# A change to a kernel

A Trainium2 kernel in raw Bass. Each change is traced through the code before it is run; then its result is given, and at the end why.

## The inputs

From the reference program:

~~~python
D_MODEL = 1024
BATCH = 1
SEQ = 256
DEPTH = 1
HEAD_DIM = 64
MOBA_HEADS = 8
SB_HEADS = 8
MOBA_WIDTH = MOBA_HEADS * HEAD_DIM
SB_WIDTH = SB_HEADS * HEAD_DIM
MOBA_BLOCK = 256
MOBA_TOPK = 3
MOBA_Q_CHUNK = 16
SB_Q_BLOCK = 128
MEM_TOKENS = 256
X_HEADS = 4
X_HEAD_DIM = 128
X_WIDTH = X_HEADS * X_HEAD_DIM
D_FF = 4 * D_MODEL
IN_COLS = 3 * MOBA_WIDTH + 3 * SB_WIDTH + 2 * D_MODEL
RMS_EPS = 1e-6
NEG = -1e30
kernel_name = "hybrid_moba_stickbreak_gated_block"
_drawn_inputs = setup_inputs
def setup_inputs(seed: int = 0) -> dict:
    key = jax.random.key(seed)
    ks = jax.random.split(key, 20)
    def w(k, shape, fan_in):
        return jax.random.normal(k, shape, jnp.float32) * (fan_in ** -0.5)
    def gain(k, shape):
        return 1.0 + 0.02 * jax.random.normal(k, shape, jnp.float32)
    L = DEPTH
    return {
        "x": jax.random.normal(ks[0], (BATCH, SEQ, D_MODEL), jnp.float32),
        "mem": jax.random.normal(ks[1], (BATCH, MEM_TOKENS, D_MODEL), jnp.float32),
        "g_mix": gain(ks[2], (L, D_MODEL)),
        "w_in": w(ks[3], (L, D_MODEL, IN_COLS), D_MODEL),
        "w_br_moba": w(ks[4], (L, MOBA_WIDTH, D_MODEL), MOBA_WIDTH),
        "w_br_sb": w(ks[5], (L, SB_WIDTH, D_MODEL), SB_WIDTH),
        "w_out": w(ks[6], (L, D_MODEL, D_MODEL), D_MODEL),
        "g_cross": gain(ks[7], (L, D_MODEL)),
        "g_mem": gain(ks[8], (L, D_MODEL)),
        "w_xq": w(ks[9], (L, D_MODEL, X_WIDTH), D_MODEL),
        "w_xkv": w(ks[10], (L, D_MODEL, 2 * X_WIDTH), D_MODEL),
        "w_xo": w(ks[11], (L, X_WIDTH, D_MODEL), X_WIDTH),
        "g_mlp": gain(ks[12], (L, D_MODEL)),
        "w_up": w(ks[13], (L, D_MODEL, D_FF), D_MODEL),
        "w_down": w(ks[14], (L, D_FF, D_MODEL), D_FF),
        "g_final": gain(ks[15], (D_MODEL,)),
    }
def setup_inputs(seed=0):
    import zlib
    import numpy as np
    out = dict(_drawn_inputs(seed))
    spreads = {}
    factors = {'g_mix': 5.273, 'g_cross': 8.0, 'g_mem': 8.0, 'g_mlp': 9.989, 'g_final': 8.056}
    for name, (base, spread) in spreads.items():
        noise = np.random.default_rng([zlib.crc32(name.encode()), seed]).standard_normal(out[name].shape)
        drawn = base * np.exp(spread * noise) if base else spread * noise
        out[name] = __import__('jax').numpy.asarray(drawn.astype(out[name].dtype))
    for name, factor in factors.items():
        out[name] = (out[name] * factor).astype(out[name].dtype)
    return out
~~~

## The kernel

This version passes the check below. Parts that the changes do not touch are left out, as marked.

~~~python
import concourse.bass as bass
from concourse import mybir
from contextlib import ExitStack
P = 128
def weight_chunks(width, xw, d, ff):
    qkv, at = 3 * width, {}
    cols = [("w_in", 0, 8, base + 256 * j, 256) for base in (0, qkv) for j in range(4)]
    cols += [("w_in", 4 * j, 4, base, 512) for base in (2 * width, qkv + 2 * width) for j in range(2)]
    at["gate"] = len(cols)
    cols += [("w_in", 0, 8, 2 * qkv + 256 * j, 256) for j in range(2 * d // 256)]
    mem_k = [("w_xkv", 0, 8, 256 * j, 256) for j in range(2)]
    mem_v = [("w_xkv", 4 * j, 4, xw, 512) for j in range(2)]
    at["mem_k0"] = len(cols)
    cols += [mem_k[0]]
    at["branch"] = len(cols)
    cols += [(w, 0, 4, 512 * n, 512) for n in range(2) for w in ("w_br_moba", "w_br_sb")]
    at["out"] = len(cols)
    cols += [("w_out", 2 * j, 2, 0, 1024) for j in range(4)]
    at["mem_k1"], at["mem_v0"], at["xq"], at["mem_v1"] = (len(cols) + j for j in (0, 1, 2, 4))
    cols += [mem_k[1], mem_v[0]] + [("w_xq", 0, 8, 256 * j, 256) for j in range(2)] + [mem_v[1]]
    at["xo"] = len(cols)
    cols += [("w_xo", 2 * j, 2, 0, 1024) for j in range(2)]
    at["up"] = len(cols)
    pairs = ff // 256
    up = [("w_up", 0, 8, 256 * i, 256) for i in range(pairs)]
# ... lines 26 to 31 left out
def hybrid_layer(nc, x, xT, mem, memT, gains, g_final, weights, ff, out):
    fp32, f32r = mybir.dt.float32, mybir.dt.float32r
    ACT, ALU = mybir.ActivationFunctionType, mybir.AluOpType
    AX = mybir.AxisListType.X
    SEQ, D = x.shape[1], x.shape[2]
    TOK = SEQ // P
    KT = D // P
    HEADS, DH = 8, 64
    WIDTH = HEADS * DH
    XH, XDH = 4, 128
    XW = XH * XDH
    RING, RAW = 4, 6
    CH = 2048
    PAIRS = ff // (2 * P)
    EPS, NEG = 1e-6, -1e30
# ... lines 47 to 49 left out
    MK = [at_chunk["mem_k0"], at_chunk["mem_k1"]]
    MV = [at_chunk["mem_v0"], at_chunk["mem_v1"]]
    LOOP0 = UP0 + 3
    LAST = len(chunks) - 1
    BODY = 12
    PEEL = (LAST - LOOP0) % BODY
    LOOP0 += PEEL
    ITERS = (LAST - LOOP0) // BODY
    assert (BODY % RING, BODY % RAW, PEEL % 4) == (0, 0, 0) and LAST == UP0 + 2 * PAIRS - 1
    PIECES = [(0, 0, 2), (0, 2, 4), (0, 4, 6), (0, 6, 8), (1, 0, 4), (1, 4, 8), (2, 0, 4), (2, 4, 8)]
    PIECE_NO = {0: 1, 1: 2, 2: 3, 4: 4, 6: 5}
    ctx = ExitStack()
    with ctx:
        at = [(nc.sbuf_base + 31) // 32 * 32]
        def place(name, shape, dt=fp32, over=None):
            size = 4
            for s in shape[1:]:
                size *= s
            offset = at[0] if over is None else over
            t = nc.alloc_sbuf_tensor_at(name, shape, dt, offset=offset)
            if over is None:
                at[0] += (size + 31) // 32 * 32
            return t, offset
        def sb(name, shape, dt=fp32, over=None):
            return place(name, shape, dt, over)[0]
        def sem(name):
            return ctx.enter_context(nc.semaphore(name))
        raw, o = place("raw", [P, RAW, CH])
        w_lo = sb("w_lo", [P, RAW, CH], f32r, over=o)
        w_hi = sb("w_hi", [P, RING, CH], f32r)
        res = sb("res", [P, TOK, D])
        hT_hi = sb("hT_hi", [P, KT, SEQ], f32r)
        hT_lo = sb("hT_lo", [P, KT, SEQ], f32r)
        mT_hi = sb("mT_hi", [P, KT, SEQ], f32r)
        mT_lo = sb("mT_lo", [P, KT, SEQ], f32r)
        qkT, o = place("qkT", [P, 16, SEQ])
        xT_raw = sb("xT_raw", [P, KT, SEQ], over=o + 8192)
        mixT_hi = sb("mixT_hi", [P, KT, SEQ], f32r, over=o)
        mixT_lo = sb("mixT_lo", [P, KT, SEQ], f32r, over=o + 8192)
        xqT = sb("xqT", [P, XH, SEQ], over=o)
        v_tok, o = place("v_tok", [P, TOK, 2 * WIDTH])
        mkT = sb("mkT", [P, XH, SEQ], over=o)
        mv_tok = sb("mv_tok", [P, TOK, XW], over=o + 4096)
        gfin = sb("gfin", [P, D], over=o)
        gateT, o = place("gateT", [P, 16, SEQ])
        xs = sb("xs", [P, TOK, D], over=o)
        memT_raw = sb("memT_raw", [P, KT, SEQ], over=o)
        mem_tok = sb("mem_tok", [P, TOK, D], over=o + 8192)
        aT_hi = sb("aT_hi", [P, 8, SEQ], f32r)
        aT_lo = sb("aT_lo", [P, 8, SEQ], f32r)
        alibi, o = place("alibi", [P, HEADS, SEQ])
        mo_u = sb("mo_u", [P, 2, 384])
        mo_pT = sb("mo_pT", [P, 2, 384])
        sb_aT = sb("sb_aT", [P, 2, 384])
        sb_t = sb("sb_t", [P, 384])
        sb_sp = sb("sb_sp", [P, 2, 384])
        gated_a = sb("gated_a", [P, 2, 512], over=o)
        gated_b = sb("gated_b", [P, 2, 512], over=o + 4096)
        x_p = sb("x_p", [P, XH, 512], over=o)
        x_pT = sb("x_pT", [P, XH, 512], over=o + 8192)
        relu = sb("relu", [P, 2, 512], over=o)
        relu2 = sb("relu2", [P, 2, 512], over=o + 4096)
        ident = sb("ident", [P, P])
        neg_tri = sb("neg_tri", [P, P])
        neg_ones = sb("neg_ones", [P, P])
        ident_r = sb("ident_r", [P, P], f32r)
        future_r = sb("future_r", [P, 2, P], f32r)
        gT = sb("gT", [P, 32])
        rstd_diag = sb("rstd_diag", [P, SEQ])
        rstd_row = sb("rstd_row", [P, 2, SEQ])
        mem_row = sb("mem_row", [P, 2, SEQ])
        half = sb("half", [P, 2])
        stat = sb("stat", [P, 5, 2])
# ... lines 123 to 133 left out
        x_rsum = sb("x_rsum", [P, XH, 2])
        assert at[0] <= nc.sbuf_usable_end
        X, MEM, X1, X2, X3 = range(5)
        G_MIX, G_CROSS, G_MEM, G_MLP = range(0, 32, 8)
        bank = [ctx.enter_context(nc.psum_tensor(f"bank{i}", [P, 512], fp32))[:, :] for i in range(8)]
        MO_S, MO_PT, SB_Z, MO_O, SB_O = 2, 3, (4, 5), 6, 7
        V_BANKS, MV_BANKS, X_S = ((0, 1), (6, 7)), (5, 2), (0, 1, 3, 6)
        X_ROW_BANK, MEM_ROW_BANK = 7, 3
        x_in = [sem(f"x_in{t}") for t in range(TOK)]
        xT_in = [sem(f"xT_in{q}") for q in range(4)]
        piece_in = [sem(f"piece_in{i}") for i in range(len(PIECES))]
        piece_hi, piece_lo = sem("piece_hi"), sem("piece_lo")
        diag_ready, row_done, row_ready = sem("diag_ready"), sem("row_done"), sem("row_ready")
        gains_in, memT_in, mem_in, gfin_in = sem("gains_in"), sem("memT_in"), sem("mem_in"), sem("gfin_in")
        raw_in = [sem(f"raw_in{s}") for s in range(RAW)]
        stored = sem("stored")
        ident_ready, masks_ready, alibi_ready = sem("ident_ready"), sem("masks_ready"), sem("alibi_ready")
        pool_step, dve_step = sem("pool_step"), sem("dve_step")
        w_hi_ready, w_lo_ready, w_used = sem("w_hi_ready"), sem("w_lo_ready"), sem("w_used")
        half_ready, sumsq_act, sumsq_dve = sem("half_ready"), sem("sumsq_act"), sem("sumsq_dve")
        rstd_ready = sem("rstd_ready")
        NAMES = {X: "x", MEM: "mem", X1: "x1", X2: "x2"}
        transposed = {n: sem(f"{NAMES[n]}_transposed") for n in (X1, X2)}
        hi_done = {n: sem(f"{s}_hi_done") for n, s in NAMES.items()}
        lo_done = {n: sem(f"{s}_lo_done") for n, s in NAMES.items()}
        qk_evac, v_evac, gate_evac = sem("qk_evac"), sem("v_evac"), sem("gate_evac")
        mo_s, mo_biased, mo_exp, mo_normed = sem("mo_s"), sem("mo_biased"), sem("mo_exp"), sem("mo_normed")
        mo_t, mo_pt, mo_av = sem("mo_t"), sem("mo_pt"), sem("mo_av")
        sb_z, sb_abs, sb_e, sb_ln = sem("sb_z"), sem("sb_abs"), sem("sb_e"), sem("sb_ln")
        sb_raw, sb_c = sem("sb_raw"), sem("sb_c")
        sb_exp, sb_av = sem("sb_exp"), sem("sb_av")
        att_hi, att_lo = sem("att_hi"), sem("att_lo")
        sig_ready = sem("sig_ready")
        mixed, mix_hi, mix_lo = sem("mixed"), sem("mix_hi"), sem("mix_lo")
        x1_ready, x2_ready = sem("x1_ready"), sem("x2_ready")
        mk_evac, mv_evac, xq_evac = sem("mk_evac"), sem("mv_evac"), sem("xq_evac")
# ... lines 170 to 177 left out
            def load(c, slot, used=None):
                if used is not None:
                    sp.wait_ge(w_used, used)
                sp.dma_start(raw[:, slot, :], weights[bass.ds(c, 1), :, :].rearrange("c p n -> (c p) n"))\
                    .then_inc(raw_in[slot], 16)
            def load_piece(i):
                c, k0, k1 = PIECES[i]
                cols = slice(k0 * 256, k1 * 256)
                sp.dma_start(raw[:, c, cols], weights[c, :, cols]).then_inc(raw_in[c] if k1 == KT else piece_in[i], 16)
# ... lines 187 to 216 left out
        def _(pool):
            steps = [0]
            def step(ins):
                steps[0] += 1
                ins.then_inc(pool_step, 1)
                pool.wait_ge(pool_step, steps[0])
            nc.gpsimd.memset(half[:, :], -0.5).then_inc(half_ready, 1)
            step(nc.gpsimd.memset(ident[:, :], 0.0))
            nc.gpsimd.affine_select(out=ident[:, :], in_=ident[:, :], compare_op=ALU.not_equal, fill=1.0, base=0,
                                    pattern=[[-1, P]], channel_multiplier=1).then_inc(ident_ready, 1)
            def rsqrt(n, t0=0, t1=TOK):
                step(nc.gpsimd.tensor_scalar(var[:, n, t0:t1], stat[:, n, t0:t1], 1.0 / D, EPS, ALU.mult, ALU.add))
                nc.gpsimd.tensor_tensor(rstd[:, n, t0:t1], var[:, n, t0:t1], half[:, t0:t1], ALU.pow)\
                    .then_inc(rstd_ready, 1)
            pool.wait_ge(half_ready, 1)
            pool.wait_ge(sumsq_act, 1)
            pool.wait_ge(sumsq_dve, 1)
            rsqrt(X)
            step(nc.gpsimd.memset(neg_ones[:, :], -1.0))
            nc.gpsimd.affine_select(out=neg_tri[:, :], in_=neg_ones[:, :], compare_op=ALU.is_ge, fill=0.0, base=0,
                                    pattern=[[-1, P]], channel_multiplier=1).then_inc(masks_ready, 1)
            step(nc.gpsimd.memset(future_r[:, :, :].bitcast(fp32), 0.0))
            step(nc.gpsimd.affine_select(out=future_r[:, :, :], in_=future_r[:, :, :].bitcast(fp32),
                                         compare_op=ALU.is_gt, fill=NEG, base=0, pattern=[[0, 2], [1, P]],
                                         channel_multiplier=-1))
            nc.gpsimd.tensor_copy(ident_r[:, :], ident[:, :]).then_inc(masks_ready, 1)
            step(nc.gpsimd.iota(alibi[:, 0, :], pattern=[[1, SEQ]], base=-P, channel_multiplier=-1,
                                allow_small_or_imprecise_dtypes=True))
            for h in range(HEADS - 1, -1, -1):
                step(nc.gpsimd.tensor_scalar(alibi[:, h, :], alibi[:, 0, :], 2.0 ** (-8.0 * (h + 1) / HEADS), 0.0,
# ... lines 247 to 253 left out
            pool.wait_ge(sumsq_dve, 3)
            rsqrt(X1)
            for t in range(TOK):
                pool.wait_ge(sumsq_act, 2 * t + 3)
                step(nc.gpsimd.tensor_scalar(var[:, X3, t:t + 1], x3_ms[:, t, 0:1], x3_ms[:, t, 1:2], EPS, ALU.add,
                                             ALU.add))
                nc.gpsimd.tensor_tensor(rstd[:, X3, t:t + 1], var[:, X3, t:t + 1], half[:, 0:1], ALU.pow)\
                    .then_inc(rstd_ready, 1)
        T_BANKS = {X1: (0, 1, 6, 7), X2: (0, 1, 7, 4)}
        def t_tile(n, k):
            return bank[T_BANKS[n][k // 2]][:, SEQ * (k % 2):SEQ * (k % 2) + SEQ]
        def bank_full(k):
            return (k // 2 + 1) * 2
        def flat(t):
            return t.rearrange("p b t -> p (b t)")
        @block.scalar
        def _(act):
            copy = nc.scalar.activation
            nc.scalar.preload_act_table_set("natural_log_exp_and_others")
            act.dma_start(gT[:, :], gains[:, :]).then_inc(gains_in, 16)
            def split_hi(slot, rslot, arrived, used):
                act.wait_ge(raw_in[rslot], arrived)
                if used is not None:
                    act.wait_ge(w_used, used)
                copy(w_hi[:, slot, :], raw[:, rslot, :], ACT.Copy).then_inc(w_hi_ready, 1)
            def split(c):
                split_hi(c % RING, c % RAW, 16 * (c // RAW + 1), c - RING + 1 if c >= RING else None)
            def high_T(n, k, dst, g):
                act.wait_ge(transposed[n], bank_full(k))
                copy(dst[:, k, :], t_tile(n, k), ACT.Copy, scale=gT[:, g + k:g + k + 1]).then_inc(hi_done[n], 1)
            def high_in(n, k, dst, whole, g):
                copy(dst[:, k, :], whole[:, k, :], ACT.Copy, scale=gT[:, g + k:g + k + 1])\
                    .then_inc(hi_done[n], 1)
            def split_piece(i):
                c, k0, k1 = PIECES[i]
                cols = slice(k0 * 256, k1 * 256)
                act.wait_ge(raw_in[c] if k1 == KT else piece_in[i], 16)
                copy(w_hi[:, c, cols], raw[:, c, cols], ACT.Copy)\
                    .then_inc(w_hi_ready if k1 == KT else piece_hi, 1)
# ... lines 293 to 301 left out
            act.wait_ge(x_in[0], 16)
            copy(xs[:, 0, :], res[:, 0, :], ACT.Square, accum_out=stat[:, X, 0:1]).then_inc(sumsq_act, 1)
            for c in range(4, 12):
                split(c)
            act.wait_ge(rstd_ready, 1)
            def v_out(b):
                act.wait_ge(w_used, 10 + 2 * b)
                for t in range(TOK):
                    copy(v_tok[:, t, b * WIDTH:(b + 1) * WIDTH], bank[V_BANKS[b][t]][:, :], ACT.Copy,
                         scale=rstd[:, X, t:t + 1]).then_inc(v_evac, 1)
            def att_high(p):
                act.wait_ge(mo_av, 2 * p + 2)
                copy(aT_hi[:, p, :], bank[MO_O][:, 0:SEQ], ACT.Copy).then_inc(att_hi, 1)
                act.wait_ge(sb_av, 2 * p + 2)
                copy(aT_hi[:, 4 + p, :], bank[SB_O][:, 0:SEQ], ACT.Copy).then_inc(att_hi, 1)
            def softplus_exp(h):
                act.wait_ge(sb_z, h + 1)
                if h:
                    act.wait_ge(sb_raw, h)
                copy(sb_t[:, :], bank[SB_Z[h % 2]][:, 0:384], ACT.Abs).then_inc(sb_abs, 1)
                act.wait_ge(sb_abs, h + 1)
                copy(sb_t[:, :], sb_t[:, :], ACT.Exp, scale=-1.0).then_inc(sb_e, 1)
                act.wait_ge(sb_e, h + 1)
                copy(sb_t[:, :], sb_t[:, :], ACT.Ln, bias=1.0).then_inc(sb_ln, 1)
                act.wait_ge(mo_biased, h + 1)
                for q, (a, b) in enumerate(((0, 128), (128, 384))):
                    last = copy(mo_u[:, h % 2, a:b], mo_u[:, h % 2, a:b], ACT.Exp, bias=mo_nmax[:, q:q + 1],
                                accum_out=mo_sum[:, q:q + 1])
                last.then_inc(mo_exp, 1)
            act.wait_ge(memT_in, 16)
            split(12)
            softplus_exp(0)
            v_out(0)
            split(13)
            for k in range(KT):
                high_in(MEM, k, mT_hi, memT_raw, G_MEM)
# ... lines 338 to 341 left out
            for h in range(HEADS):
                act.wait_ge(sb_c, h + 1)
                if h >= 2:
                    act.wait_ge(sb_av, h - 1)
                copy(sb_aT[:, h % 2, :], bank[SB_Z[h % 2]][:, 0:384], ACT.Exp).then_inc(sb_exp, 1)
                if h + 1 < HEADS:
                    softplus_exp(h + 1)
# ... lines 349 to 352 left out
            for n in range(2):
                for b in range(2):
                    s = gateT[:, 8 * b + 4 * n:8 * b + 4 * n + 4, :]
                    copy(s, s, ACT.Sigmoid).then_inc(sig_ready, 1)
                if n == 0:
                    split(24)
            for j in range(4):
                act.wait_ge(mixed, j + 1)
                copy(flat(mixT_hi[:, 2 * j:2 * j + 2, :]), gated_a[:, j % 2, :], ACT.Copy).then_inc(mix_hi, 1)
                if j == 1:
                    split(25)
                    split(26)
            nc.scalar.preload_act_table_set("natural_log_exp_and_others")
            for c in range(27, 32):
                split(c)
            for k in range(KT):
                high_T(X1, k, hT_hi, G_CROSS)
            split(32)
            split(33)
            for j in range(2):
                act.wait_ge(w_used, XQ0 + j + 1)
                copy(flat(xqT[:, 2 * j:2 * j + 2, :]), bank[(7, 4)[j]][:, :], ACT.Copy).then_inc(xq_evac, 1)
                if j == 0:
                    split(34)
# ... lines 377 to 390 left out
            for p in range(2):
                act.wait_ge(x_av, 2 * p + 2)
                copy(flat(aT_hi[:, 2 * p:2 * p + 2, :]), bank[p][:, :], ACT.Copy).then_inc(xo_hi, 1)
            split(37)
            split(38)
# ... lines 396 to 398 left out
            def square_relu(b, used, relu_free, mine):
                act.wait_ge(w_used, used)
                if relu_free is not None:
                    act.wait_ge(u_sq, relu_free)
                copy(relu[:, b, :], bank[b][:, :], ACT.Relu).then_inc(u_relu, 1)
                act.wait_ge(u_relu, mine)
                copy(flat(aT_hi[:, 4 + 2 * b:6 + 2 * b, :]), relu[:, b, :], ACT.Square).then_inc(u_hi, 1)
            square_relu(0, UP0 + 1, None, 1)
            square_relu(1, UP0 + 2, None, 2)
            def mlp_steps(first, n, i=0):
                for c in range(first, first + n, 2):
                    for d in (c + 1, c + 2):
                        split_hi(d % RING, d % RAW, 16 * (BODY // RAW) * i + 16 * (d // RAW + 1),
                                 BODY * i + (d - RING + 1))
                    u = (c - UP0 + 1) // 2
                    square_relu(u % 2, BODY * i + (c + 1), BODY // 2 * i + (u - 1), BODY // 2 * i + (u + 1))
# ... lines 415 to 423 left out
            act.wait_ge(rstd_ready, 5)
            copy(xs[:, 1, D // 2:D], xs[:, 1, D // 2:D], ACT.Copy, scale=rstd[:, X3, 1:2]).then_inc(fin_act, 1)
        @block.vector
        def _(dve):
            steps = [0]
            def step(ins):
                steps[0] += 1
                ins.then_inc(dve_step, 1)
                dve.wait_ge(dve_step, steps[0])
            sub = ALU.subtract
            def low(dst, whole, high):
                return nc.vector.tensor_tensor(dst, whole, high.bitcast(fp32), sub)
            def split_lo(slot, rslot, hi):
                dve.wait_ge(w_hi_ready, hi)
                low(w_lo[:, rslot, :], raw[:, rslot, :], w_hi[:, slot, :]).then_inc(w_lo_ready, 1)
            def split(c):
                split_lo(c % RING, c % RAW, c + 1)
            def low_T(n, k, hi, lo, g):
                dve.wait_ge(hi_done[n], bank_full(k))
                nc.vector.scalar_tensor_tensor(lo[:, k, :], t_tile(n, k), gT[:, g + k:g + k + 1],
                                               hi[:, k, :].bitcast(fp32), ALU.mult, sub).then_inc(lo_done[n], 1)
            def sum_squares(scratch, src, n, t):
                return nc.vector.tensor_tensor_reduce(out=scratch, in0=src, in1=src, scale=1.0, scalar=0.0,
                                                      op0=ALU.mult, op1=ALU.add, accum_out=stat[:, n, t:t + 1])
            def low_in(n, k, hi, lo, whole, g):
                dve.wait_ge(hi_done[n], k + 1)
                nc.vector.scalar_tensor_tensor(lo[:, k, :], whole[:, k, :], gT[:, g + k:g + k + 1],
                                               hi[:, k, :].bitcast(fp32), ALU.mult, sub).then_inc(lo_done[n], 1)
            def split_piece(i):
                c, k0, k1 = PIECES[i]
                cols = slice(k0 * 256, k1 * 256)
                dve.wait_ge(*((w_hi_ready, c + 1) if k1 == KT else (piece_hi, PIECE_NO[i])))
                low(w_lo[:, c, cols], raw[:, c, cols], w_hi[:, c, cols])\
                    .then_inc(w_lo_ready if k1 == KT else piece_lo, 1)
            def diagonal(n, rows):
                dve.wait_ge(rstd_ready, rows)
                for t in range(TOK):
                    last = nc.vector.tensor_scalar(rstd_diag[:, t * P:(t + 1) * P], ident[:, :], rstd[:, n, t:t + 1],
                                                   -1.0, ALU.mult, ALU.mult)
                last.then_inc(diag_ready, 1)
            def spread(dst, b, rows):
                dve.wait_ge(row_done, rows)
                for j in range(2):
                    last = nc.vector.tensor_copy(dst[:, j, :], bank[b][:, 0:SEQ])
                last.then_inc(row_ready, 1)
            dve.wait_ge(gains_in, 16)
            for q in range(4):
                for k in (2 * q, 2 * q + 1):
                    low_in(X, k, hT_hi, hT_lo, xT_raw, G_MIX)
                split_piece(q)
            for i in range(4, len(PIECES)):
                split_piece(i)
# ... lines 476 to 493 left out
            def att_low(p):
                for b, o in enumerate((MO_O, SB_O)):
                    dve.wait_ge(att_hi, 2 * p + b + 1)
                    low(aT_lo[:, 4 * b + p, :], bank[o][:, 0:SEQ], aT_hi[:, 4 * b + p, :]).then_inc(att_lo, 1)
            def scores(h):
                dve.wait_ge(mo_s, h + 1)
                if h >= 2:
                    dve.wait_ge(mo_t, h - 1)
                for q, (a, b, c) in enumerate(((0, 128, 128), (128, 384, 0))):
                    last = nc.vector.tensor_tensor_reduce(out=mo_u[:, h % 2, a:b], in0=bank[MO_S][:, a:b],
                                                          in1=alibi[:, h, c:SEQ], scale=1.0, scalar=-3e38,
                                                          op0=ALU.add, op1=ALU.max, accum_out=mo_max[:, q:q + 1])
                step(last)
                nc.vector.tensor_scalar(mo_nmax[:, :], mo_max[:, :], -1.0, None, ALU.mult).then_inc(mo_biased, 1)
                dve.wait_ge(sb_ln, h + 1)
                if h >= 2:
                    dve.wait_ge(sb_c, h - 1)
                nc.vector.scalar_tensor_tensor(sb_sp[:, h % 2, :], bank[SB_Z[h % 2]][:, 0:384], 0.0, sb_t[:, :],
                                               ALU.max, ALU.add).then_inc(sb_raw, 1)
                dve.wait_ge(mo_exp, h + 1)
                step(nc.vector.reciprocal(mo_rsum[:, :], mo_sum[:, :]))
                for q, (a, b) in enumerate(((0, 128), (128, 384))):
                    last = nc.vector.tensor_scalar(mo_u[:, h % 2, a:b], mo_u[:, h % 2, a:b], mo_rsum[:, q:q + 1], None,
                                                   ALU.mult)
                last.then_inc(mo_normed, 1)
            dve.wait_ge(alibi_ready, HEADS)
            scores(0)
            diagonal(MEM, 2)
            split(13)
            spread(mem_row, MEM_ROW_BANK, 2)
            for k in range(KT):
                low_in(MEM, k, mT_hi, mT_lo, memT_raw, G_MEM)
# ... lines 526 to 542 left out
            def mem_k_out(i, b):
                dve.wait_ge(row_ready, 2)
                dve.wait_ge(w_used, MK[i] + 1)
                nc.vector.tensor_tensor(flat(mkT[:, 2 * i:2 * i + 2, :]), bank[b][:, :], flat(mem_row[:, :, :]),
                                        ALU.mult).then_inc(mk_evac, 1)
# ... lines 548 to 570 left out
            def wait_tile(t, c, n, used):
                i = 2 * t + c
                dve.wait_ge(*((tile_done, 3 * n + i + 1) if i < 3 else (w_used, used)))
            def add_residual(n, used, banks, done):
                for t in range(TOK):
                    for c in range(2):
                        wait_tile(t, c, n, used)
                        s = res[:, t, 512 * c:512 * c + 512]
                        last = nc.vector.tensor_tensor(s, bank[banks[2 * t + c]][:, :], s, ALU.add)
                    last.then_inc(done, 1)
# ... lines 581 to 591 left out
            dve.wait_ge(rstd_ready, 3)
            step(nc.vector.tensor_scalar(x_scale[:, :], rstd[:, X1, :], XDH ** -0.5, None, ALU.mult))
            for h in range(XH):
                dve.wait_ge(x_s, h + 1)
                step(nc.vector.tensor_reduce(x_max[:, h, :], bank[X_S[h]][:, :].rearrange("p (t k) -> p t k", t=TOK),
                                             axis=AX, op=ALU.max))
                nc.vector.scalar_tensor_tensor(x_bias[:, h, :], x_max[:, h, :], -1.0, x_scale[:, :], ALU.mult,
                                               ALU.mult).then_inc(x_biased, 1)
            for h in range(XH):
                dve.wait_ge(x_exp, h + 1)
                step(nc.vector.reciprocal(x_rsum[:, h, :], x_sum[:, h, :]))
                for t in range(TOK):
                    s = x_p[:, h, SEQ * t:SEQ * t + SEQ]
                    last = nc.vector.tensor_scalar(s, s, x_rsum[:, h, t:t + 1], None, ALU.mult)
                last.then_inc(x_normed, 1)
            for h in range(XH):
                dve.wait_ge(x_t, h + 1)
                nc.vector.tensor_copy(x_pT[:, h, :], bank[(7, 4)[h % 2]][:, :]).then_inc(x_pt, 1)
            split(34)
            split(35)
            for p in range(2):
                dve.wait_ge(xo_hi, p + 1)
                low(flat(aT_lo[:, 2 * p:2 * p + 2, :]), bank[p][:, :], flat(aT_hi[:, 2 * p:2 * p + 2, :]))\
                    .then_inc(xo_lo, 1)
            split(36)
            split(37)
            add_residual(1, XO0 + 2, (2, 3, 5, 6), x2_ready)
            for k in range(KT):
                low_T(X2, k, hT_hi, hT_lo, G_MLP)
            split(38)
            split(39)
            for t in range(TOK):
                last = sum_squares(xs[:, t, :], res[:, t, :], X2, t)
            step(last)
            step(nc.vector.tensor_scalar(var[:, X2, :], stat[:, X2, :], 1.0 / D, EPS, ALU.mult, ALU.add))
            step(nc.vector.reciprocal(rstd[:, X2, :], var[:, X2, :]))
            def square_low(b, n):
                dve.wait_ge(u_relu, n)
                nc.vector.tensor_tensor(relu2[:, b, :], relu[:, b, :], relu[:, b, :], ALU.mult).then_inc(u_sq, 1)
                dve.wait_ge(u_sq, n)
                dve.wait_ge(u_hi, n)
                low(flat(aT_lo[:, 4 + 2 * b:6 + 2 * b, :]), relu2[:, b, :], flat(aT_hi[:, 4 + 2 * b:6 + 2 * b, :]))\
                    .then_inc(u_lo, 1)
            square_low(0, 1)
            square_low(1, 2)
            def mlp_steps(first, n, i=0):
                for c in range(first, first + n, 2):
                    for d in (c + 1, c + 2):
                        split_lo(d % RING, d % RAW, BODY * i + (d + 1))
                    u = (c - UP0 + 1) // 2
                    square_low(u % 2, BODY // 2 * i + (u + 1))
# ... lines 643 to 645 left out
            def x3(t, c):
                wait_tile(t, c, 2, LAST + 1)
                s = res[:, t, 512 * c:512 * c + 512]
                nc.vector.scalar_tensor_tensor(s, bank[(2, 3, 5, 6)[2 * t + c]][:, :], rstd[:, X2, t:t + 1], s,
                                               ALU.mult, ALU.add).then_inc(x3_ready, 1)
            def gain(t, c):
                s = slice(512 * c, 512 * c + 512)
                dve.wait_ge(x3_ready, TOK * t + c + 1)
                nc.vector.tensor_tensor(xs[:, t, s], res[:, t, s], gfin[:, s], ALU.mult).then_inc(gained, 1)
            def normed(t, cols):
                dve.wait_ge(gained, 2 * t + 2)
                dve.wait_ge(rstd_ready, 4 + t)
                nc.vector.tensor_scalar(xs[:, t, cols], xs[:, t, cols], rstd[:, X3, t:t + 1], None, ALU.mult)\
                    .then_inc(fin, 1)
# ... lines 660 to 668 left out
        def _(pe):
            mm, tr = nc.tensor.matmul, nc.tensor.transpose
            def weights_T(c, xh, xl, k0, nk, outs, used, kt_wait=None, between=None):
                cols = CH // nk
                if used is not None:
                    pe.wait_ge(w_lo_ready, used)
                order = [(k, m) for m in range(len(outs)) for k in range(nk)]
                if kt_wait:
                    order = [(k, m) for k in range(nk) for m in range(len(outs))]
                for k, m in order:
                    if kt_wait and m == 0:
                        kt_wait(k)
                    if between and (k, m) == (0, 1):
                        between()
                    at_ = k * cols + m * P
                    wh, wl = w_hi[:, c % RING, at_:at_ + P], w_lo[:, c % RAW, at_:at_ + P]
                    first = k == 0 and (m == 0 or not kt_wait)
                    for n, (w, v) in enumerate(((wh, xh), (wh, xl), (wl, xh))):
                        last = mm(outs[m], w, v[:, k0 + k, :], start=first and n == 0, stop=k == nk - 1 and n == 2,
                                  skip_group_check=bool(kt_wait))
                last.then_inc(w_used, 1)
            def weights_move(chunk, xh, xl, k0, nk, outs, used, start, stop, tiles=False, between=None):
                cols = CH // nk
                wh, wl = w_hi[:, chunk % RING, :], w_lo[:, chunk % RAW, :]
                pe.wait_ge(w_lo_ready, used)
                for t in range(TOK):
                    if between and t == 1:
                        between()
                    for cs in ([[0], [1]] if tiles else [range(cols // 512)]):
                        for k in range(nk):
                            sh, sl = xh[:, k0 + k, t * P:(t + 1) * P], xl[:, k0 + k, t * P:(t + 1) * P]
                            for n, (s, w) in enumerate(((sh, wh), (sh, wl), (sl, wh))):
                                for c in cs:
                                    last = mm(outs[t][c], s, w[:, k * cols + 512 * c:k * cols + 512 * c + 512],
                                              start=start and k == 0 and n == 0, stop=stop and k == nk - 1 and n == 2)
                        if tiles and (t, cs) != (TOK - 1, [1]):
                            last.then_inc(tile_done, 1)
                last.then_inc(w_used, 1)
            def halves(b):
                return [bank[b][:, 0:SEQ], bank[b][:, SEQ:2 * SEQ]]
            def transpose_stream(n, src, ready):
                for t in range(TOK):
                    pe.wait_ge(ready, t + 1)
                    for k in range(KT):
                        last = tr(t_tile(n, k)[:, t * P:(t + 1) * P], src[:, t, k * P:(k + 1) * P], ident[:, :])
                        if t == TOK - 1:
                            last.then_inc(transposed[n], 1)
            def chunk0_tile(k):
                pe.wait_ge(lo_done[X], k + 1)
                if k % 2 == 0:
                    pe.wait_ge(*((piece_lo, k // 2 + 1) if k < 6 else (w_lo_ready, 1)))
            def halved_tile(c):
                def wait(k):
                    if k % 4 == 0:
                        pe.wait_ge(*((piece_lo, 3 + c) if k == 0 else (w_lo_ready, c + 1)))
                return wait
            def spread_rstd(b, n):
                pe.wait_ge(masks_ready, 1)
                pe.wait_ge(diag_ready, n)
                mm(bank[b][:, 0:SEQ], neg_ones[:, :], rstd_diag[:, :], start=True, stop=True).then_inc(row_done, 1)
            for c in range(8):
                if c == X_ROW_BANK:
# ... lines 731 to 734 left out
            def scores(h):
                r = slice(DH * (h % 2), DH * (h % 2) + DH)
                q, k = qkT[r, h // 2, :], qkT[r, 4 + h // 2, :]
                s = bank[MO_S]
                if h:
                    pe.wait_ge(mo_biased, h)
                mm(s[:, 0:128], q[:, 0:P], k[:, 0:P], start=True, stop=True)
                mm(s[:, 128:384], q[:, P:SEQ], k, start=True, stop=True).then_inc(mo_s, 1)
                q, k = qkT[r, 8 + h // 2, :], qkT[r, 12 + h // 2, :]
                z = bank[SB_Z[h % 2]]
                if h >= 2:
                    pe.wait_ge(sb_exp, h - 1)
                mm(z[:, 0:256], k[:, 0:P], q, start=True, stop=False, skip_group_check=True)
                mm(z[:, 256:384], k[:, P:SEQ], q[:, P:SEQ], start=False, stop=False, skip_group_check=True)
                if h == 0:
                    pe.wait_ge(masks_ready, 2)
                mm(z[:, 0:384].rearrange("p (b q) -> p b q", b=3)[:, 0:3:2, :], ident_r[:, :], future_r[:, :, :],
                   start=False, stop=False, skip_group_check=True).then_inc(sb_z, 1)
            for c in range(8, 12):
                b, j = divmod(c - 8, 2)
# ... lines 755 to 763 left out
            for h in range(HEADS):
# ... lines 765 to 770 left out
                for m in range(2):
                    for kk in range(KT):
                        a = kk * 256 + m * P
                        wh, wl = w_hi[:, c % RING, a:a + P], w_lo[:, c % RAW, a:a + P]
                        for n, (w, v) in enumerate(((wh, hT_hi), (wh, hT_lo), (wl, hT_hi))):
                            last = mm(halves(h % 2)[m], w, v[:, kk, :], start=kk == 0 and n == 0,
                                      stop=kk == KT - 1 and n == 2)
                    if m == 0:
                        z, sp_ = bank[SB_Z[h % 2]], sb_sp[:, h % 2, :]
                        pe.wait_ge(sb_raw, h + 1)
                        mm(z[:, 0:256], neg_tri[:, :], sp_[:, 0:256], start=False, stop=False, skip_group_check=True)
                        mm(z[:, 128:256], neg_ones[:, :], sp_[:, 256:384], start=False, stop=False,
                           skip_group_check=True)
                        mm(z[:, 256:384], neg_tri[:, :], sp_[:, 256:384], start=False, stop=True,
                           skip_group_check=True).then_inc(sb_c, 1)
                        pe.wait_ge(mo_normed, h + 1)
                        if h:
                            pe.wait_ge(mo_pt, h)
                        else:
                            pe.wait_ge(row_ready, 2)
# ... lines 791 to 802 left out
                for b, (o, a_, done) in enumerate(((bank[MO_O], mo_pT, mo_av), (bank[SB_O], sb_aT, sb_av))):
# ... lines 804 to 808 left out
                    mm(o[r, 128:256], v_tok[:, 1, v0:v0 + DH], a_[:, 256:384], start=False, stop=True)\
                        .then_inc(done, 1)
            pe.wait_ge(lo_done[MEM], KT)
            weights_T(MK[0], mT_hi, mT_lo, 0, KT, halves(3), MK[0] + 1)
            pe.wait_ge(gate_evac, 8)
# ... lines 814 to 834 left out
            weights_move(MV[0], mT_hi, mT_lo, 0, 4, mv_out, MV[0] + 1, True, False)
            pe.wait_ge(lo_done[X1], KT)
            pe.wait_ge(mk_evac, 2)
            def cross_scores(p):
                pe.wait_ge(xq_evac, p + 1)
                for h in (2 * p, 2 * p + 1):
                    for t in range(TOK):
                        last = mm(bank[X_S[h]][:, SEQ * t:SEQ * t + SEQ], xqT[:, h, t * P:(t + 1) * P], mkT[:, h, :],
                                  start=True, stop=True)
                    last.then_inc(x_s, 1)
# ... lines 845 to 869 left out
            transpose_stream(X2, res, x2_ready)
            def up(u, i=0, kt_wait=None):
                if u >= 2:
                    pe.wait_ge(u_relu, BODY // 2 * i + (u - 1))
                c = UP0 + max(2 * u - 1, 0)
                weights_T(c, hT_hi, hT_lo, 0, KT, halves(u % 2), BODY * i + (c + 1), kt_wait)
            def down(u, i=0, start=False, stop=False):
                pe.wait_ge(u_lo, BODY // 2 * i + (u + 1))
                c = min(UP0 + 2 * u + 2, LAST)
                weights_move(c, aT_hi, aT_lo, 4 + 2 * (u % 2), 2, acc, BODY * i + (c + 1), start, stop, tiles=stop)
            up(0, kt_wait=lambda k: pe.wait_ge(lo_done[X2], max(k + 1, 2)))
            up(1)
            down(0, start=True)
            first = 2 + PEEL // 2
            for u in range(2, first):
                up(u)
                down(u - 1)
            with pe.Fori(0, ITERS) as i:
# ... lines 888 to 891 left out
def kernel(**inputs):
# ... lines 893 to 895 left out
    def transposed(a):
        return a[0].T.reshape(-1, P, a.shape[1]).transpose(1, 0, 2)
    ff, width, xw = inputs["w_up"].shape[2], inputs["w_br_moba"].shape[1], inputs["w_xq"].shape[2]
    chunks, _ = weight_chunks(width, xw, inputs["x"].shape[2], ff)
# ... lines 900 to 906 left out
    for name, a in laid_out.items():
        a = np.ascontiguousarray(a)
        arrays[f"in_{name}_dram"] = a
        args.append(nc.dram_tensor(f"in_{name}_dram", a.shape, mybir.dt.from_np(a.dtype), kind="ExternalInput").ap())
    shape = inputs["x"].shape
    out = nc.dram_tensor("out_dram", shape, mybir.dt.float32, kind="ExternalOutput").ap()
# ... lines 913 to 915 left out
~~~

## The check

Each version is built for the chip and then run in the instruction-level simulator with its race detector on. The run must end, and the outputs must be finite and agree with the reference within bounds. A version can fail by a data race, a semaphore race, a deadlock, NaN or inf, wrong values, a read of memory that it has not written, or a refusal by the build. The simulator fills memory that was never written with NaN and refuses most reads of bytes that still belong to an earlier tile. The race detector takes semaphore waits and drains, with what follows from them, as order. Queue order serves between TensorE's matmuls and transposes, except in the row-tile case below; on another engine it does not order a compute instruction's write after an earlier compute instruction's read, whatever the distance. It also counts as data races, when nothing orders them, two engines on one PSUM bank and 32-partition quadrant, reads included; two matmuls from different row tiles of one tiling mode into one bank and quadrant; and two Pool instructions in which different Q7 cores both read or both write the same 16 partitions, the cores being counted from each operand's start partition. A wait on an engine's compute instruction covers its earlier compute instructions. Most reads of SBUF or PSUM bytes last written under another tensor's name are refused, padding included.

## Change 1, to the kernel above

~~~diff
--- before.py
+++ after.py
@@ -83,6 +83,7 @@
         mT_hi = sb("mT_hi", [P, KT, SEQ], f32r)
         mT_lo = sb("mT_lo", [P, KT, SEQ], f32r)
         qkT, o = place("qkT", [P, 16, SEQ])
+        zeros = sb("zeros", [P, P], over=o)
         xT_raw = sb("xT_raw", [P, KT, SEQ], over=o + 8192)
         mixT_hi = sb("mixT_hi", [P, KT, SEQ], f32r, over=o)
         mixT_lo = sb("mixT_lo", [P, KT, SEQ], f32r, over=o + 8192)
@@ -102,7 +103,9 @@
         mo_pT = sb("mo_pT", [P, 2, 384])
         sb_aT = sb("sb_aT", [P, 2, 384])
         sb_t = sb("sb_t", [P, 384])
-        sb_sp = sb("sb_sp", [P, 2, 384])
+        sb_sp = sb("sb_sp", [P, 384])
+        sp_hi = sb("sp_hi", [P, 384], f32r)
+        sp_lo = sb("sp_lo", [P, 384], f32r)
         gated_a = sb("gated_a", [P, 2, 512], over=o)
         gated_b = sb("gated_b", [P, 2, 512], over=o + 4096)
         x_p = sb("x_p", [P, XH, 512], over=o)
@@ -110,9 +113,9 @@
         relu = sb("relu", [P, 2, 512], over=o)
         relu2 = sb("relu2", [P, 2, 512], over=o + 4096)
         ident = sb("ident", [P, P])
-        neg_tri = sb("neg_tri", [P, P])
         neg_ones = sb("neg_ones", [P, P])
         ident_r = sb("ident_r", [P, P], f32r)
+        neg_tri_r = sb("neg_tri_r", [P, P], f32r)
         future_r = sb("future_r", [P, 2, P], f32r)
         gT = sb("gT", [P, 32])
         rstd_diag = sb("rstd_diag", [P, SEQ])
@@ -137,6 +140,7 @@
         G_MIX, G_CROSS, G_MEM, G_MLP = range(0, 32, 8)
         bank = [ctx.enter_context(nc.psum_tensor(f"bank{i}", [P, 512], fp32))[:, :] for i in range(8)]
         MO_S, MO_PT, SB_Z, MO_O, SB_O = 2, 3, (4, 5), 6, 7
+        WARM_UP = 12
         V_BANKS, MV_BANKS, X_S = ((0, 1), (6, 7)), (5, 2), (0, 1, 3, 6)
         X_ROW_BANK, MEM_ROW_BANK = 7, 3
         x_in = [sem(f"x_in{t}") for t in range(TOK)]
@@ -148,6 +152,7 @@
         raw_in = [sem(f"raw_in{s}") for s in range(RAW)]
         stored = sem("stored")
         ident_ready, masks_ready, alibi_ready = sem("ident_ready"), sem("masks_ready"), sem("alibi_ready")
+        zeros_ready = sem("zeros_ready")
         pool_step, dve_step = sem("pool_step"), sem("dve_step")
         w_hi_ready, w_lo_ready, w_used = sem("w_hi_ready"), sem("w_lo_ready"), sem("w_used")
         half_ready, sumsq_act, sumsq_dve = sem("half_ready"), sem("sumsq_act"), sem("sumsq_dve")
@@ -160,7 +165,7 @@
         mo_s, mo_biased, mo_exp, mo_normed = sem("mo_s"), sem("mo_biased"), sem("mo_exp"), sem("mo_normed")
         mo_t, mo_pt, mo_av = sem("mo_t"), sem("mo_pt"), sem("mo_av")
         sb_z, sb_abs, sb_e, sb_ln = sem("sb_z"), sem("sb_abs"), sem("sb_e"), sem("sb_ln")
-        sb_raw, sb_c = sem("sb_raw"), sem("sb_c")
+        sb_raw, sp_hi_done, sp_lo_done, sb_c = sem("sb_raw"), sem("sp_hi_done"), sem("sp_lo_done"), sem("sb_c")
         sb_exp, sb_av = sem("sb_exp"), sem("sb_av")
         att_hi, att_lo = sem("att_hi"), sem("att_lo")
         sig_ready = sem("sig_ready")
@@ -233,7 +238,7 @@
             pool.wait_ge(sumsq_dve, 1)
             rsqrt(X)
             step(nc.gpsimd.memset(neg_ones[:, :], -1.0))
-            nc.gpsimd.affine_select(out=neg_tri[:, :], in_=neg_ones[:, :], compare_op=ALU.is_ge, fill=0.0, base=0,
+            nc.gpsimd.affine_select(out=neg_tri_r[:, :], in_=neg_ones[:, :], compare_op=ALU.is_ge, fill=0.0, base=0,
                                     pattern=[[-1, P]], channel_multiplier=1).then_inc(masks_ready, 1)
             step(nc.gpsimd.memset(future_r[:, :, :].bitcast(fp32), 0.0))
             step(nc.gpsimd.affine_select(out=future_r[:, :, :], in_=future_r[:, :, :].bitcast(fp32),
@@ -259,11 +264,13 @@
                                              ALU.add))
                 nc.gpsimd.tensor_tensor(rstd[:, X3, t:t + 1], var[:, X3, t:t + 1], half[:, 0:1], ALU.pow)\
                     .then_inc(rstd_ready, 1)
-        T_BANKS = {X1: (0, 1, 6, 7), X2: (0, 1, 7, 4)}
+        T_AT = {X1: [(b, m) for b in (0, 1, 6, 7) for m in range(2)],
+                X2: [(0, 0), (1, 0), (7, 0), (4, 0), (2, 0), (2, 1), (3, 0), (3, 1)]}
         def t_tile(n, k):
-            return bank[T_BANKS[n][k // 2]][:, SEQ * (k % 2):SEQ * (k % 2) + SEQ]
-        def bank_full(k):
-            return (k // 2 + 1) * 2
+            b, m = T_AT[n][k]
+            return bank[b][:, SEQ * m:SEQ * m + SEQ]
+        def bank_full(n, k):
+            return 1 + max(j for j in range(KT) if T_AT[n][j][0] == T_AT[n][k][0])
         def flat(t):
             return t.rearrange("p b t -> p (b t)")
         @block.scalar
@@ -279,7 +286,7 @@
             def split(c):
                 split_hi(c % RING, c % RAW, 16 * (c // RAW + 1), c - RING + 1 if c >= RING else None)
             def high_T(n, k, dst, g):
-                act.wait_ge(transposed[n], bank_full(k))
+                act.wait_ge(transposed[n], bank_full(n, k))
                 copy(dst[:, k, :], t_tile(n, k), ACT.Copy, scale=gT[:, g + k:g + k + 1]).then_inc(hi_done[n], 1)
             def high_in(n, k, dst, whole, g):
                 copy(dst[:, k, :], whole[:, k, :], ACT.Copy, scale=gT[:, g + k:g + k + 1])\
@@ -328,6 +335,8 @@
                     last = copy(mo_u[:, h % 2, a:b], mo_u[:, h % 2, a:b], ACT.Exp, bias=mo_nmax[:, q:q + 1],
                                 accum_out=mo_sum[:, q:q + 1])
                 last.then_inc(mo_exp, 1)
+                act.wait_ge(sb_raw, h + 1)
+                copy(sp_hi[:, :], sb_sp[:, :], ACT.Copy).then_inc(sp_hi_done, 1)
             act.wait_ge(memT_in, 16)
             split(12)
             softplus_exp(0)
@@ -362,9 +371,12 @@
                 if j == 1:
                     split(25)
                     split(26)
+                if j == 2:
+                    split(27)
+            for c in range(28, 31):
+                split(c)
             nc.scalar.preload_act_table_set("natural_log_exp_and_others")
-            for c in range(27, 32):
-                split(c)
+            split(31)
             for k in range(KT):
                 high_T(X1, k, hT_hi, G_CROSS)
             split(32)
@@ -439,7 +451,7 @@
             def split(c):
                 split_lo(c % RING, c % RAW, c + 1)
             def low_T(n, k, hi, lo, g):
-                dve.wait_ge(hi_done[n], bank_full(k))
+                dve.wait_ge(hi_done[n], bank_full(n, k))
                 nc.vector.scalar_tensor_tensor(lo[:, k, :], t_tile(n, k), gT[:, g + k:g + k + 1],
                                                hi[:, k, :].bitcast(fp32), ALU.mult, sub).then_inc(lo_done[n], 1)
             def sum_squares(scratch, src, n, t):
@@ -466,6 +478,7 @@
                 for j in range(2):
                     last = nc.vector.tensor_copy(dst[:, j, :], bank[b][:, 0:SEQ])
                 last.then_inc(row_ready, 1)
+            nc.vector.memset(zeros[:, :], 0.0).then_inc(zeros_ready, 1)
             dve.wait_ge(gains_in, 16)
             for q in range(4):
                 for k in (2 * q, 2 * q + 1):
@@ -506,9 +519,9 @@
                 step(last)
                 nc.vector.tensor_scalar(mo_nmax[:, :], mo_max[:, :], -1.0, None, ALU.mult).then_inc(mo_biased, 1)
                 dve.wait_ge(sb_ln, h + 1)
-                if h >= 2:
-                    dve.wait_ge(sb_c, h - 1)
-                nc.vector.scalar_tensor_tensor(sb_sp[:, h % 2, :], bank[SB_Z[h % 2]][:, 0:384], 0.0, sb_t[:, :],
+                if h:
+                    dve.wait_ge(sb_c, h)
+                nc.vector.scalar_tensor_tensor(sb_sp[:, :], bank[SB_Z[h % 2]][:, 0:384], 0.0, sb_t[:, :],
                                                ALU.max, ALU.add).then_inc(sb_raw, 1)
                 dve.wait_ge(mo_exp, h + 1)
                 step(nc.vector.reciprocal(mo_rsum[:, :], mo_sum[:, :]))
@@ -516,6 +529,8 @@
                     last = nc.vector.tensor_scalar(mo_u[:, h % 2, a:b], mo_u[:, h % 2, a:b], mo_rsum[:, q:q + 1], None,
                                                    ALU.mult)
                 last.then_inc(mo_normed, 1)
+                dve.wait_ge(sp_hi_done, h + 1)
+                low(sp_lo[:, :], sb_sp[:, :], sp_hi[:, :]).then_inc(sp_lo_done, 1)
             dve.wait_ge(alibi_ready, HEADS)
             scores(0)
             diagonal(MEM, 2)
@@ -597,6 +612,8 @@
                                              axis=AX, op=ALU.max))
                 nc.vector.scalar_tensor_tensor(x_bias[:, h, :], x_max[:, h, :], -1.0, x_scale[:, :], ALU.mult,
                                                ALU.mult).then_inc(x_biased, 1)
+                if h == 1:
+                    split(34)
             for h in range(XH):
                 dve.wait_ge(x_exp, h + 1)
                 step(nc.vector.reciprocal(x_rsum[:, h, :], x_sum[:, h, :]))
@@ -607,12 +624,11 @@
             for h in range(XH):
                 dve.wait_ge(x_t, h + 1)
                 nc.vector.tensor_copy(x_pT[:, h, :], bank[(7, 4)[h % 2]][:, :]).then_inc(x_pt, 1)
-            split(34)
-            split(35)
             for p in range(2):
                 dve.wait_ge(xo_hi, p + 1)
                 low(flat(aT_lo[:, 2 * p:2 * p + 2, :]), bank[p][:, :], flat(aT_hi[:, 2 * p:2 * p + 2, :]))\
                     .then_inc(xo_lo, 1)
+            split(35)
             split(36)
             split(37)
             add_residual(1, XO0 + 2, (2, 3, 5, 6), x2_ready)
@@ -692,10 +708,10 @@
                 wh, wl = w_hi[:, chunk % RING, :], w_lo[:, chunk % RAW, :]
                 pe.wait_ge(w_lo_ready, used)
                 for t in range(TOK):
-                    if between and t == 1:
-                        between()
                     for cs in ([[0], [1]] if tiles else [range(cols // 512)]):
                         for k in range(nk):
+                            if between and (t, k) == (0, 1):
+                                between()
                             sh, sl = xh[:, k0 + k, t * P:(t + 1) * P], xl[:, k0 + k, t * P:(t + 1) * P]
                             for n, (s, w) in enumerate(((sh, wh), (sh, wl), (sl, wh))):
                                 for c in cs:
@@ -713,6 +729,9 @@
                         last = tr(t_tile(n, k)[:, t * P:(t + 1) * P], src[:, t, k * P:(k + 1) * P], ident[:, :])
                         if t == TOK - 1:
                             last.then_inc(transposed[n], 1)
+            pe.wait_ge(zeros_ready, 1)
+            for _ in range(WARM_UP):
+                mm(bank[7][:, 0:P], zeros[:, :], zeros[:, :], start=True, stop=True)
             def chunk0_tile(k):
                 pe.wait_ge(lo_done[X], k + 1)
                 if k % 2 == 0:
@@ -776,12 +795,13 @@
                             last = mm(halves(h % 2)[m], w, v[:, kk, :], start=kk == 0 and n == 0,
                                       stop=kk == KT - 1 and n == 2)
                     if m == 0:
-                        z, sp_ = bank[SB_Z[h % 2]], sb_sp[:, h % 2, :]
+                        z = bank[SB_Z[h % 2]]
                         pe.wait_ge(sb_raw, h + 1)
-                        mm(z[:, 0:256], neg_tri[:, :], sp_[:, 0:256], start=False, stop=False, skip_group_check=True)
-                        mm(z[:, 128:256], neg_ones[:, :], sp_[:, 256:384], start=False, stop=False,
+                        mm(z[:, 128:256], neg_ones[:, :], sb_sp[:, 256:384], start=False, stop=False,
                            skip_group_check=True)
-                        mm(z[:, 256:384], neg_tri[:, :], sp_[:, 256:384], start=False, stop=True,
+                        pe.wait_ge(sp_lo_done, h + 1)
+                        mm(z[:, 0:384], neg_tri_r[:, :], sp_hi[:, :], start=False, stop=False, skip_group_check=True)
+                        mm(z[:, 0:384], neg_tri_r[:, :], sp_lo[:, :], start=False, stop=True,
                            skip_group_check=True).then_inc(sb_c, 1)
                         pe.wait_ge(mo_normed, h + 1)
                         if h:
@@ -877,7 +897,7 @@
                 pe.wait_ge(u_lo, BODY // 2 * i + (u + 1))
                 c = min(UP0 + 2 * u + 2, LAST)
                 weights_move(c, aT_hi, aT_lo, 4 + 2 * (u % 2), 2, acc, BODY * i + (c + 1), start, stop, tiles=stop)
-            up(0, kt_wait=lambda k: pe.wait_ge(lo_done[X2], max(k + 1, 2)))
+            up(0, kt_wait=lambda k: pe.wait_ge(lo_done[X2], k + 1))
             up(1)
             down(0, start=True)
             first = 2 + PEEL // 2
~~~

### Trace

1. Hunks in order.
   - `zeros` [P,128] fp32 is placed over the first 512 bytes of `qkT`.
   - `sb_sp` loses its double buffer; `sp_hi` and `sp_lo` (f32r) are added.
   - `neg_tri` becomes `neg_tri_r` (f32r), written by Pool `affine_select`.
   - `WARM_UP`, `zeros_ready`, `sp_hi_done` and `sp_lo_done` are added.
   - `T_AT` replaces `T_BANKS`: X2 tiles 0..3 sit alone in banks 0, 1, 7, 4, tiles 4,5 in bank 2 and 6,7 in bank 3. `bank_full` takes n.
   - ACT: `sp_hi` copy in `softplus_exp`; `split(27)` to `split(30)` move ahead of the table preload.
   - DVE: zeros memset, `sb_c` wait, `sp_lo`, places of `split(34)` and `split(35)`.
   - PE: `between` moves, twelve warm-up matmuls go to bank 7, the `sb_c` group changes, and `up(0)` waits on `k + 1`.

2. Space, in bytes per partition. raw 49152, w_hi 32768, res 8192, hT 16384, mT 16384, qkT 16384, v_tok 8192, gateT 16384, aT 16384 and alibi 8192 give 188416. Old mo_u, mo_pT and sb_aT add 9216, sb_t 1536, sb_sp 3072, the four [P,P] masks 2048, future_r 1024, gT 128, rstd_diag 1024, the two rows 4096, half and stat 96, reaching 210656. The eleven names used but not shown (var, rstd, x3_ms, mo_max, mo_nmax, mo_sum, mo_rsum, x_scale, x_max, x_bias, x_sum) are small, at 32 or 64 bytes each; with x_rsum they come to about 448, so about 211104. The change adds 1536 (−1536 + 2·1536): about 212640. The Trainium skill's SBUF page gives roughly 208 KiB usable, 212992. It fits by about 350 bytes if `nc.sbuf_base` is small; the base and the exact end are not shown. This stays a residual risk.

3. Does anything read `zeros` badly? `memset(zeros).then_inc(zeros_ready, 1)` precedes `pe.wait_ge(zeros_ready, 1)`. `xT_raw` starts at o+8192, clear of the 512 bytes. Later `qkT` evacuations follow PE chunk matmuls, issued after the warm-ups; a wait on `w_used` covers the earlier PE reads, and PE itself waited for the memset. The evacuation lines are left out, but they cannot take chunk results without such a wait. Bank 7 gets twelve start=True products of finite zeros, and only PE writes it until its row or chunk result. This closes.

4. Single `sb_sp`: can head h overwrite it while PE or ACT still reads? DVE does `if h: dve.wait_ge(sb_c, h)` before writing. For h=1, sb_c 1 comes from the last z matmul of head 0, after `pe.wait_ge(sp_lo_done, 1)`, which follows `sp_hi_done` 1. So PE's `neg_ones` read, ACT's copy and DVE's `low` of head 0 are all finished. h=4 needs sb_c 4, and h=7 needs sb_c 7, in the same way.

5. `sp_hi` and `sp_lo` reuse: ACT waits `sb_raw, h + 1`, which DVE increments after seeing sb_c h, so PE has left `sp_hi` of head h−1. DVE writes `sp_lo` after the same sb_c wait. DVE's own read-after-write of `sb_sp` is covered: `sp_hi_done` h+1 comes from ACT after sb_raw h+1. No race here.

6. Does the new chain lock? sb_c(h+1) needs sp_lo_done h+1, hence mo_exp and mo_normed of h. ACT issues `softplus_exp(h)` before its `act.wait_ge(sb_c, h + 1)`. Inside it, sb_raw h+1 is raised by DVE before DVE waits mo_exp h+1, so the two do not face each other. DVE's stricter sb_c wait adds nothing: sb_ln h+1 already follows ACT's wait for sb_c h. At h=0 no sb_c wait exists. PE formerly waited mo_normed immediately after this group anyway. At h=7 no later softplus is issued. The chain advances.

7. Arithmetic and bank of z. Old: cols 0..255 and 256..383 by the triangle, 128..255 by ones times cols 256..383. New: the triangle over 0..383 with hi then lo, and the same ones term. The sum is the same, since lo = sp − hi. The group was opened by start=True in `scores`, and all 384 columns were written then, so start=False adds. PE waits sb_raw first, by which ACT's Abs and DVE's read of that bank are over. ACT's Exp waits sb_c, raised by the last matmul. Both operands of the new matmuls are f32r, with rounded outputs written by ACT, DVE and Pool; 384 columns fit a bank. `neg_tri_r` is covered by PE's `masks_ready` 2.

8. X2 transposes: bank 2 and 3 still hold the cross output, so can PE write them too early? For t=0 PE waits x2_ready 1, incremented after DVE's two adds from banks 2 and 3; t=1 adds read 5 and 6. Safe. `bank_full` for X2 gives 1,2,3,4,6,6,8,8; for X1 the old 2,2,4,4,6,6,8,8. `transposed` rises in k order at t=1. Tile 4 is read by ACT at transposed 6, with PE done in bank 2, and by DVE at hi_done 6, with ACT done there.

9. `up(0)` at k=0 writes both halves of bank 0 after lo_done 1. Only tile 0 lives in bank 0, and its ACT read preceded its DVE read, so the old `max(…, 2)` is not needed. k=7 waits for 8, after which `up(1)` enters bank 1 and `down(0)` banks 2 and 3. No collision.

10. Splits. Chunks: gate 12, mem_k0 20, branch 21, out 25, mem_k1 29, mem_v0 30, xq 31, mem_v1 33, xo 34, up 36. ACT `split(27)` waits w_used 24, within the branch chunks that mixed 3 already implies. `split(28)` to `split(30)` wait 25, 26, 27 after all mix_hi. The new place of the preload matters little: only Copy runs there, and the Trainium skill's ScalarE page says copy is in every set. DVE `split(34)` needs w_hi_ready 35, issued by ACT after the first xq evacuation, needing no x_biased. `split(35)` later still precedes chunk 35's use, which needs xo results. The w_lo_ready order is unchanged.

11. `between` at (0,1) now runs inside an open accumulation group. Its callers are left out; whether tiles=True accompanies one cannot be seen. Work sent to other banks would not disturb the group's bits, and no printed line shows a conflict.

12. Weighing: no printed line yields a certain fault. The riskiest new access is PE's transposes into banks 2 and 3, closed by `pe.wait_ge(ready, t + 1)`; the `sb_sp` reuse is closed by `dve.wait_ge(sb_c, h)`. The tight space and the unseen `between` callers leave some doubt. The forecast is a pass.

Verdict before the run: it passes the check (chance of passing: 82 in 100).

### Result

The version passed the check.

## Why change 1 passed

A near version failed with a data race:

~~~text
RaceCondition: Single-core race (core 0)
WRITE(alibi_72) without proper synchronization with prior op READ(zeros_85) which is PE instruction #12, but this WRITE is only synchronized with PE instructions through #0.
Prior Instruction I-1611 :  PE Matmult out=[dt.float32@bank7_set:[[512, 128], [1, 128]]] in=[dt.float32@zeros_85_set:[[128, 128], [1, 128]], dt.float32@zeros_85_set:[[128, 128], [1, 128]]] start_tensor_calc=True stop_tensor_calc=True tile_size=(128, 128) tile_position=(0, 0) 
Current Instruction I-357 :  PL Iota out=[dt.float32@alibi_72_set:[[2048, 128], [1, 256]]] pattern=[[1, 256]] base=-128 channel_multiplier=-1  update:S[pool_step]++1
~~~

From that version to this one:

~~~diff
--- before.py
+++ after.py
@@ -84,4 +84,5 @@
         mT_lo = sb("mT_lo", [P, KT, SEQ], f32r)
         qkT, o = place("qkT", [P, 16, SEQ])
+        zeros = sb("zeros", [P, P], over=o)
         xT_raw = sb("xT_raw", [P, KT, SEQ], over=o + 8192)
         mixT_hi = sb("mixT_hi", [P, KT, SEQ], f32r, over=o)
@@ -111,5 +112,4 @@
         x_pT = sb("x_pT", [P, XH, 512], over=o + 8192)
         relu = sb("relu", [P, 2, 512], over=o)
-        zeros = sb("zeros", [P, P], over=o)
         relu2 = sb("relu2", [P, 2, 512], over=o + 4096)
         ident = sb("ident", [P, P])
~~~

The easiest place to break was the home of `zeros`. It has no bytes of its own, so the next writer of its bytes must be ordered after the twelve warm-up matmuls that read it. Here `zeros = sb("zeros", [P, P], over=o)` stands after `qkT`. The bytes are next written by the evacuations of the first chunks. Those lines are left out, but they take matmul results that PE issues after the warm-ups. A wait on PE's `w_used` therefore covers the earlier reads; that this is the wait used is likely, not printed.

The near version placed the same tile after `alibi`, where `o` is the offset of `alibi`. Its message names the pair: PE instruction #12, reading `zeros_85` into bank 7, and the Pool `Iota` writing `alibi_72`, synchronized with PE only through #0. The printed Pool lines before that iota wait on `half_ready`, `sumsq_act`, `sumsq_dve` and `pool_step`, and none of these shows a PE read finished.

The deciding rule comes from the message and the check: a write over bytes another engine reads needs a semaphore that follows the read. What the near version would do on a chip is not run.

The trace in hindsight. Step 3 decided it: PE waits `zeros_ready`, and the next writers of `qkT` take results of later PE work. 

Step 3 rested on left-out evacuation lines. Step 2's total, recounted as 212640, left out `sbuf_base` and the exact end; the build accepting the kernel settles that doubt. Step 10's claim that `mixed` 3 implies `w_used` 24 rested on left-out lines. Step 11 left the callers of `between` unseen; the pass settles that for the simulator.

Step 12 named the transposes into banks 2 and 3 as the riskiest access. The near version failed instead at the bytes of `zeros`, which step 3 had closed.

To carry over. When a change lays a scratch tile over another tensor's bytes, find the first later writer of those bytes on every engine and the semaphore that orders it after the last scratch read. A host tensor filled early by Pool offers no such wait on PE unless one is written.
